# A change to a kernel

A Trainium2 kernel in Tile. Each change is traced through the code before it is run; then its result is given, and at the end why.

## The inputs

From the reference program:

~~~python
D_MODEL = 1024
BATCH = 1
SEQ = 256
DEPTH = 1
MEM_LEN = 256
EPS = 1e-6
CHUNK = 64
SSD_D_INNER = D_MODEL
SSD_HEAD_DIM = 64
SSD_HEADS = SSD_D_INNER // SSD_HEAD_DIM
SSD_GROUPS = 2
SSD_STATE = 128
SSD_CONV = 4
SSD_CONV_CH = SSD_D_INNER + 2 * SSD_GROUPS * SSD_STATE
DT_MIN = 1e-3
DT_MAX = 1e-1
GLA_HEADS = 4
GLA_DK = D_MODEL // 2
GLA_DV = D_MODEL
GLA_HEAD_K = GLA_DK // GLA_HEADS
GLA_HEAD_V = GLA_DV // GLA_HEADS
GLA_GATE_RANK = 16
GLA_TAU = 16.0
XATTN_HEADS = 4
XATTN_HEAD_DIM = D_MODEL // XATTN_HEADS
D_FF = -((-8 * D_MODEL) // (3 * 256)) * 256
IN_SIZES = (SSD_D_INNER, SSD_CONV_CH, SSD_HEADS,
            GLA_DK, GLA_DK, GLA_DV, GLA_DV, GLA_GATE_RANK,
            D_MODEL, D_MODEL)
IN_WIDTH = sum(IN_SIZES)
DEPTH_2 = 2
N_META = 16
N_MIXERS = 2
SB_HEADS = 16
SB_HEAD_DIM = D_MODEL // SB_HEADS
Q_BLOCK = 128
LRU_WIDTH = D_MODEL
LRU_BLOCKS = 8
LRU_BLOCK_DIM = LRU_WIDTH // LRU_BLOCKS
CONV_WIDTH = 4
LRU_C = 8.0
D_FF_2 = 4 * D_MODEL
def setup_inputs(seed=0):
    out = dict(first_inputs(seed))
    for name, value in second_inputs(seed + 1).items():
        if name != "x":
            out[name + "_2"] = value
    return out
def setup_inputs(seed=0):
    import zlib
    import numpy as np
    out = dict(_drawn_inputs(seed))
    spreads = {}
    factors = {'ssd_conv_b': 3.063,
     'ssd_norm': 4.524,
     'gla_b_a': 8.0,
     'gla_norm': 7.939,
     'norm_xattn': 8.0,
     'norm_mem': 8.0,
     'norm_ffn': 3.404,
     'norm_mix_2': 3.08,
     'lru_conv_b_2': 23.107,
     'lru_b_rg_2': 114.941,
     'lru_b_ig_2': 29.187,
     'norm_final_2': 23.511,
     'norm_mlp_2': 4.298}
    for name, (base, spread) in spreads.items():
        noise = np.random.default_rng([zlib.crc32(name.encode()), seed]).standard_normal(out[name].shape)
        drawn = base * np.exp(spread * noise) if base else spread * noise
        out[name] = __import__('jax').numpy.asarray(drawn.astype(out[name].dtype))
    for name, factor in factors.items():
        out[name] = (out[name] * factor).astype(out[name].dtype)
    return out
~~~

## The kernel

This version passes the check below. Parts that the changes do not touch are left out, as marked.

~~~python
from contextlib import ExitStack
import numpy as np
import concourse.bass as bass
from concourse import mybir
F32 = mybir.dt.float32
F32R = mybir.dt.float32r
AF = mybir.ActivationFunctionType
ALU = mybir.AluOpType
AX = mybir.AxisListType
PSUM = bass.MemoryType.PSUM
P = 128
D = 1024
KD = D // P
S = 256
META = 16
T = S + META
# ... lines 17 to 30 left out
VEC = {}
# ... lines 32 to 39 left out
    VEC[_n] = _c
    _c += _w
N_VEC = _c
# ... lines 43 to 48 left out
def constants():
    c = np.zeros((P, N_CON), np.float32)
    i = np.arange(P)
    def put(name, a):
        c[: a.shape[0], CON[name] : CON[name] + a.shape[1]] = a
# ... lines 54 to 58 left out
def selectors():
    i = np.arange(P)
    i2 = np.zeros((P, 16), np.float32)
    i2[:16] = np.eye(16)
    i2[32:48] = np.eye(16)
    def neg(n):
        return np.where(i[:, None] >= np.arange(n)[None, :], NEG, 0.0).astype(np.float32)
    return np.concatenate([i2, neg(144), neg(128), neg(16)], 1)
class Weights:
    def __init__(self, nc, ctx, tc, w, raw=3, parts=5):
        self.nc = nc
        self.w = w
        self.raw_p = ctx.enter_context(tc.tile_pool(name="wraw", bufs=raw))
        self.hi_p = ctx.enter_context(tc.tile_pool(name="whi", bufs=parts))
        self.lo_p = ctx.enter_context(tc.tile_pool(name="wlo", bufs=parts))
        self.ahead_split = parts - 1
        self.ahead_load = parts - 1 + raw
        self.raw = {}
        self.split = {}
        self.loaded = 0
        self.done = 0
        self.order = []
    def load_to(self, n):
        while self.loaded < min(n, N_CHUNKS):
            t = self.raw_p.tile([P, 1024], F32, name="wraw")
# ... lines 84 to 86 left out
    def split_to(self, n):
        while self.done < min(n, N_CHUNKS):
            self.load_to(self.done + 1)
            raw = self.raw.pop(self.done)
            hi = self.hi_p.tile([P, 1024], F32R, name="whi")
            lo = self.lo_p.tile([P, 1024], F32R, name="wlo")
            self.nc.scalar.copy(hi, raw)
            self.nc.vector.tensor_tensor(lo, raw, hi.bitcast(F32), ALU.subtract)
            self.split[self.done] = (hi, lo)
            self.done += 1
    def get(self, *blocks):
        n, c = divmod(len(self.order), 8)
# ... lines 99 to 105 stand in the diff
        s = slice(c * P, (c + len(blocks)) * P)
# ... lines 107 to 132 stand in the diff
    copy = nc.scalar.copy
    tt = nc.vector.tensor_tensor
    ts = nc.vector.tensor_scalar
    stt = nc.vector.scalar_tensor_tensor
    mm = nc.tensor.matmul
    side = Side()
    cp = ctx.enter_context(tc.tile_pool(name="const", bufs=1))
    xs_p = ctx.enter_context(tc.tile_pool(name="xs", bufs=3))
    sm = ctx.enter_context(tc.tile_pool(name="small", bufs=2))
    ps_m = ctx.enter_context(tc.tile_pool(name="ps_m", bufs=4, space=PSUM))
    ps_a = ctx.enter_context(tc.tile_pool(name="ps_a", bufs=4, space=PSUM))
    h = cp.tile([P, KD, T], F32, name="h")
    hR = h[:, :, META:]
    con = cp.tile([P, N_CON], F32, name="con")
    vec = cp.tile([P, N_VEC], F32, name="vec")
    W = Weights(nc, ctx, tc, w)
    nc.sync.dma_start(vec, vecs)
    for k in range(0, KD, 2):
        nc.sync.dma_start(h[:, k : k + 2, META:], xT[:, k : k + 2, :])
        W.load_to(k // 2 + 1)
# ... lines 153 to 156 left out
    def V(name, i=0, rows=slice(0, P)):
        return vec[rows, VEC[name] + i : VEC[name] + i + 1]
    ident = C("ident")
    eps = cp.tile([P, 1], F32, name="eps")
    nc.vector.memset(eps, EPS)
# ... lines 162 to 165 left out
    identR = cp.tile([P, P], F32R, name="identR")
    neg = cp.tile([P, 288], F32R, name="neg")
    def tables(name):
        nc.scalar.preload_act_table_set(name)
    def psum_m():
        return ps_m.tile([P, 512], F32, name="psm")
    def psum_a():
        return ps_a.tile([P, 512], F32, name="psa")
    def show(name, ap):
        if dbg is not None and name in dbg:
            nc.sync.dma_start(dbg[name], ap)
    def flat(ap):
        return ap.rearrange("p a b -> p (a b)")
    class Split:
        def __init__(self, n=T, tiles=KD, pool=None, tag="xs"):
            pool = pool or xs_p
# ... lines 182 to 217 stand in the diff
        mm(ps, lhsT=wl, rhs=xh, start=False, stop=stop)
    def beat():
        if len(W.order) % 4 == 0:
            side.tick()
    def linear(x, cols, evac, n, c0=0, outer=0, mid=None):
        kk = x.hi.shape[1]
        sl = slice(c0, c0 + n)
        groups = [cols[:outer]] if outer else []
        groups += [[c] for c in cols[outer:]]
        i = 0
        for g in groups:
            pss = [psum_m()[:, :n] for _ in g]
# ... lines 230 to 247 stand in the diff
                mm(ps, lhsT=x.hi[:, k, s], rhs=wh, start=k == 0, stop=False)
                mm(ps, lhsT=x.hi[:, k, s], rhs=wl, start=False, stop=False)
                mm(ps, lhsT=x.lo[:, k, s], rhs=wh, start=False, stop=k == KD - 1)
            if k < KD - 1:
                beat()
        for i, ps in enumerate(pss):
            copy(dst[:, i, half * 512 : (half + 1) * 512], ps)
        beat()
    def transpose(ps, src):
        nc.tensor.transpose(ps, src, ident[: src.shape[0], : src.shape[0]])
    def softplus_small(dst, src, temps):
        na, e, u, l, d, q = temps
        stt(na, src, -1.0, src, ALU.mult, ALU.min)
        act(e, na, AF.Exp)
        yield
        ts(u, e, 1.0, None, ALU.add)
        act(l, u, AF.Ln)
        ts(d, u, -1.0, 1e-30, ALU.add, ALU.max)
        nc.vector.reciprocal(d, d)
        yield
        tt(q, l, e, ALU.mult)
        tt(q, q, d, ALU.mult)
        stt(e, u, 1.0, e, ALU.is_equal, ALU.mult)
        tt(q, q, e, ALU.add)
# ... lines 272 to 291 stand in the diff
        def tmp(name, tag="t", bufs=3):
            return wp.tile([P, 260], F32, name=name, tag=tag, bufs=bufs)
        ones512 = p.tile([P, P], F32, name="ones512")
        nc.gpsimd.memset(ones512, 1.0 / 512)
        ones256 = p.tile([P, P], F32, name="ones256")
        nc.gpsimd.memset(ones256, 1.0 / 256)
        hgn = p.tile([P, 2], F32, name="hgn")
# ... lines 299 to 304 left out
        sr = p.tile([P, KD, S], F32, name="sr")
        da = sr[:80, 2, :]
        wa = flat(sr)[:80, :512]
        nc.sync.dma_start(wa[64:80, :], wa2)
# ... lines 309 to 314 stand in the diff
            act(e, b16[:, i, :], AF.Exp, scale=-1.0 / 16)
# ... lines 316 to 327 stand in the diff
        xbc = sp.tile([P, 12, S], F32, name="xbc")
        xt = sp.tile([P, 2, 16, 64], F32, name="xt")
        cb = sp.tile([P, 2, 384], F32, name="cb")
        sz = sp.tile([P, KD, S], F32, name="sz")
        st = sp.tile([48, 384], F32R, name="cst")
        i2 = sp.tile([48, 16], F32R, name="i2")
# ... lines 334 to 347 stand in the diff
            else:
                copy(pad[:, 3 : S + 3], ps)
            convs.append(side.add(conv_rest(i, pad)))
        def conv_rest(i, pad):
            y = tmp("cv", "cv", 2)[:, :S]
            ts(y, pad[:, :S], V("conv_w", i), V("conv_b", i), ALU.mult, ALU.add)
            stt(y, pad[:, 1 : 1 + S], V("conv_w", 12 + i), y, ALU.mult, ALU.add)
            yield
            for j in range(2, 4):
                stt(y, pad[:, j : j + S], V("conv_w", 12 * j + i), y, ALU.mult, ALU.add)
            act(xbc[:, i, :], y, AF.Silu)
        def gates_gen():
            free = [xt.rearrange("p a b c -> p (a b c)")[:48, i * S : (i + 1) * S] for i in range(8)]
            R = cb.rearrange("p a b -> p (a b)")[:16]
            r48 = slice(0, 48)
            v, dt = free[6], free[7]
            ts(v, da[:48], V("dt_bias", 0, r48), None, ALU.add)
            eA = sm.tile([48, 1], F32, name="eA")
            act(eA, V("A_log", 0, r48), AF.Exp)
            yield from softplus_small(dt, v, free[:6])
            yield
            a, msk, cs = free[0], free[1], free[2]
            ts(a, dt, eA, -1.0, ALU.mult, ALU.mult)
# ... lines 371 to 386 left out
        def decay_gen():
            es = []
            for hh in range(4):
                ps = psum_a()[:, :S]
                mm(ps, lhsT=wa[64:80, hh * P : (hh + 1) * P], rhs=da[64:80, :], start=True, stop=True)
                va, e = sz[:, hh, :], sz[:, 4 + hh, :]
                ts(va, ps, V("gla_b_a", hh), None, ALU.add)
                stt(e, va, -1.0, va, ALU.mult, ALU.min)
            yield
            act(flat(sz[:, 4:, :]), flat(sz[:, 4:, :]), AF.Exp)
            yield
            act(flat(sz[:, 4:, :]), flat(sz[:, 4:, :]), AF.Ln, bias=one)
            yield
            msk = tmp("gm")[:, :S]
            nc.gpsimd.memset(msk, 1.0)
            nc.gpsimd.memset(msk.rearrange("p (c l) -> p c l", l=64)[:, :, 0:1], 0.0)
            for hh in range(4):
                va, e = sz[:, hh, :], sz[:, 4 + hh, :]
                stt(va, va, 0.0, e, ALU.min, ALU.subtract)
                nc.vector.tensor_tensor_scan(b16[:, hh, :], msk, va, 0.0, ALU.mult, ALU.add)
                if hh == 1:
                    yield
            bl = b16.rearrange("p a (c l) -> p (a c) l", l=64)[:, :, 63]
            act(dec, bl, AF.Exp, scale=1.0 / 16)
# ... lines 411 to 436 stand in the diff
        def ssd_head():
            for j in range(0, 8, 2):
                for t in range(2):
                    ps = psum_a()
# ... lines 441 to 449 left out
            for g in range(2):
# ... lines 451 to 454 left out
                copy(cb[:, g, P : 2 * P], ps[:, 2 * P : 384])
                copy(cb[:, g, 2 * P :], ps[:, P : 2 * P])
                copy(cb[:, g, :P], ps[:, :P])
                yield
        macc = p.tile([P, 2, S], F32, name="macc")
        ys = Split(S)
        def ssd_pair(j):
# ... lines 462 to 494 left out
            yj = sz[:, j, :]
            t_ = tmp("yy")[:, :S]
            stt(t_, xbc[:, j, :], V("ssd_D", j), yp, ALU.mult, ALU.add)
            tt(yj, t_, yj, ALU.mult)
            yield
            if j % 4 == 0:
                act(macc[:, g, :], yj, AF.Square)
            else:
                t_ = tmp("y2")[:, :S]
                act(t_, yj, AF.Square)
                tt(macc[:, g, :], macc[:, g, :], t_, ALU.add)
        def ssd_norm():
            rs = b16[:, :2, :]
            tables("natural_log_exp_and_others")
            rms(flat(rs), flat(macc), ones512)
            tables("exp_and_others")
            yield
# ... lines 512 to 518 stand in the diff
        for j in range(8):
            side.add(ssd_pair(j))
        rc = [("w_in", OFF["r"] + i * P) for i in range(8)]
        linear(xn, rc, ev_r, S)
        linear(xn, [("w_in", OFF["q"] + i * P) for i in range(4)], ev_q, S)
        linear(xn, [("w_in", OFF["k"] + i * P) for i in range(4)], ev_k, S)
        for half in range(2):
            tok_half(xn, "w_in", OFF["v"] + half * 512, vG, half)
        side.finish()
        side.add(ssd_norm())
        side.finish()
        show("sz", flat(sz))
        ssd.close()
        yg = Split(S)
        def gla_head(hh):
            qd = wp.tile([P, P], F32, name="qd")
            kd = wp.tile([P, P], F32, name="kd")
            nc.vector.tensor_copy(qd[:, :64], qt[:, hh, 128:192])
            ts(qd[:, 64:], qt[:, hh, 192:], dec[:, 4 * hh + 2 : 4 * hh + 3], None, ALU.mult)
            ts(kd[:, :64], kh[:, hh, :64], dec[:, 4 * hh + 1 : 4 * hh + 2], None, ALU.mult)
            nc.vector.tensor_copy(kd[:, 64:], kh[:, hh, 64:128])
            yield
            ps = psum_a()
            mm(ps[:, :P], lhsT=kt[:, hh, :P], rhs=qt[:, hh, :P], start=True, stop=True)
# ... lines 543 to 558 left out
            for c in range(2):
                o = op[:, c * S : (c + 1) * S]
                vc = slice(hh * 256 + c * P, hh * 256 + (c + 1) * P)
# ... lines 562 to 564 left out
            act(b16[:, hh, :], op[:, :S], AF.Square)
            t_ = tmp("o2")[:, :S]
            act(t_, op[:, S:], AF.Square)
            for c in range(2):
                j = 2 * hh + c
                stt(sr[:, j, :], op[:, c * S : (c + 1) * S], hgn[:, c : c + 1], sr[:, j, :], ALU.mult, ALU.mult)
            yield
            tt(b16[:, hh, :], b16[:, hh, :], t_, ALU.add)
        def gla_norm(hp, before=None):
            while before in side.q:
                yield
            rs = macc
            tables("natural_log_exp_and_others")
            rms(flat(rs), flat(b16[:, 2 * hp : 2 * hp + 2, :]), ones256)
            tables("exp_and_others")
            yield
# ... lines 581 to 587 stand in the diff
        kT = mem_p.tile([P, KD, S], F32, name="kTm")
        vM = mem_p.tile([P, 2, D], F32, name="vM")
        nc.sync.dma_start(kT, memT)
        gates_x = ExitStack()
        gp = gates_x.enter_context(tc.tile_pool(name="gates", bufs=1, side="right"))
        gates = gp.tile([P, 16, S], F32, name="gates")
        def ev_gate(i, ps):
            act(gates[:, i, :], ps, AF.Tanh, scale=0.5)
        def mem_norm():
            sq = vM.rearrange("p a b -> p (a b)")
            act(sq, flat(kT), AF.Square)
            yield
            for n in (1024, 512, 256):
                tt(sq[:, :n], sq[:, :n], sq[:, n : 2 * n], ALU.add)
            yield
            rm = sm.tile([P, T], F32, name="rstd", bufs=2)[:, :S]
            tables("natural_log_exp_and_others")
            rms(rm, sq[:, :S], onesD)
            tables("exp_and_others")
            yield
            for k in range(KD):
                stt(kT[:, k, :], kT[:, k, :], V("norm_mem", k), rm, ALU.mult, ALU.mult)
                if k % 2:
                    yield
        for hh in range(4):
            side.add(gla_head(hh))
        side.add(gla_norm(1, side.add(gla_norm(0))))
        side.add(mem_norm())
        gc = [("w_in", OFF["gs"] + i * P) for i in range(16)]
        linear(xn, gc[:13], ev_gate, S)
        side.finish()
        show("sr", flat(sr))
        left.close()
        left = ExitStack()
        p = left.enter_context(tc.tile_pool(name="memx", bufs=1))
        wp = left.enter_context(tc.tile_pool(name="memw", bufs=2))
# ... lines 624 to 630 stand in the diff
        side.finish()
        linear(m, [("w_xkv", i * P) for i in range(8)], lambda i, ps: copy(kT[:, i, :], ps), S)
        tok_half(m, "w_xkv", D, vM, 0)
        mg = Split(S)
        half = {}
        def ev_up(j):
            def ev(i, ps):
                if i == 0:
                    half[0] = wp.tile([P, S], F32, name="m0")
                    stt(half[0], gates[:, j, :], 1.0, ps, ALU.add, ALU.mult)
                else:
# ... lines 642 to 648 stand in the diff
            linear(ys, [("w_up_ssd", j * P)], ev, S)
            linear(yg, [("w_up_gla", j * P)], lambda i, ps: ev(1, ps), S)
        tables("natural_log_exp_and_others")
        n = Split(S)
# ... lines 653 to 660 stand in the diff
        xa = ExitStack()
        p = xa.enter_context(tc.tile_pool(name="xa", bufs=1))
        wp = xa.enter_context(tc.tile_pool(name="xaw", bufs=2))
        qx = p.tile([P, KD, S], F32, name="qx")
        o = Split(S)
        def ev_qx(i, ps):
            tt(qx[:, i, :], ps, rst[1], ALU.mult)
            if i % 2:
                heads.append(side.add(attend(i // 2)))
        def attend(hh):
            pr = wp.tile([P, 2, S], F32, name="pr")
            smx = wp.tile([P, 8], F32, name="smx")
            yield
            ps = psum_a()
            for t in range(2):
                for c in range(2):
                    j = 2 * hh + c
                    mm(
                        ps[:, t * S : (t + 1) * S], lhsT=qx[:, j, t * P : (t + 1) * P], rhs=kT[:, j, :],
# ... lines 680 to 682 left out
            ts(smx[:, 2:4], smx[:, :2], -1.0 / 16, None, ALU.mult)
            yield
            for t in range(2):
                act(
                    pr[:, t, :], ps[:, t * S : (t + 1) * S], AF.Exp, bias=smx[:, 2 + t : 3 + t],
                    scale=1.0 / 16, accum_out=smx[:, 4 + t : 5 + t],
                )
            nc.vector.reciprocal(smx[:, 6:8], smx[:, 4:6])
            for t in range(2):
                ts(pr[:, t, :], pr[:, t, :], smx[:, 6 + t : 7 + t], None, ALU.mult)
# ... lines 693 to 698 left out
            pT = wp.tile([P, 2, S], F32, name="pT")
            copy(flat(pT), ps)
            yield
            while hh >= 2 and not vdone:
                yield
            op = psum_a()
            for c in range(2):
# ... lines 706 to 712 stand in the diff
            rst[1] = mom2.rstd()
        linear(n, [("w_xq", i * P) for i in range(8)], ev_qx, S, outer=3, mid=rstd_x)
        tok_half(m, "w_xkv", D + 512, vM, 1)
        vdone.append(1)
        side.finish(*heads[:3])
        n = Split(S)
# ... lines 719 to 726 stand in the diff
        left.close()
        right.close()
        with tc.tile_pool(name="ff", bufs=1) as p, tc.tile_pool(name="ffw", bufs=2) as wp:
            hid = Split(S, FF // P, p, "hid")
            keep = {}
            def rstd_f():
                rst[2] = mom3.rstd()
                tables("silu_and_others")
            def ev_ff(i, ps):
# ... lines 736 to 767 stand in the diff
        with tc.tile_pool(name="sb", bufs=1) as p, tc.tile_pool(name="sbw", bufs=2) as wp:
            vT = p.tile([P, 3, D], F32, name="vT")
            tri = p.tile([P, P], F32R, name="tri")
            nc.vector.tensor_copy(tri, C("trige"))
            ones = p.tile([P, P], F32R, name="ones")
            nc.vector.tensor_copy(ones, one.to_broadcast([P, P]))
            kpad = [p.tile([P, 384], F32, name=f"kpad{i}") for i in range(3)]
            for t_ in kpad:
# ... lines 776 to 781 stand in the diff
                mm(ps, lhsT=onesD, rhs=acc2.acc, start=True, stop=True)
# ... lines 783 to 790 stand in the diff
            def residual():
                for k in range(KD):
                    tt(hR[:, k, :], hR[:, k, :], rf, ALU.mult)
                    yield
            o = Split(T)
            def v_task(i, t_):
                yield
                pt = psum_m()
                for c in range(2):
                    transpose(pt[:, c * P : (c + 1) * P], t_[:, c * P : (c + 1) * P])
                transpose(pt[:16, 256:384], t_[:, 256:])
                f = slice(i * P, (i + 1) * P)
                copy(vT[:, :2, f], pt[:, :256].rearrange("p (a b) -> p a b", b=P))
                copy(vT[:16, 2, f], pt[:16, 256:384])
                vdone.append(i)
            PARTS = ((0, 144, 0, 128, 272), (144, 288, 128, 128, 272), (288, 416, 0, 0, 128), (416, 432, 256, 256, 272))
            def pair(j, q, k):
                z = [psum_a()[:, :432] for _ in range(2)]
                for lo_, hi_, ks, q0, q1 in PARTS:
                    for i in range(2):
                        hp = slice(64 * i, 64 * i + 64)
# ... lines 812 to 826 left out
                hi = wp.tile([P, 2, 432], F32R, name="sphi")
# ... lines 828 to 832 left out
                for i in range(2):
                    last = S_[i][:, :288].rearrange("p (a b) -> p a b", b=144)[:, :, 128:]
                    for s in (hi, lo):
                        mm(S_[i], lhsT=tri, rhs=s[:, i, :], start=s is hi, stop=False)
                        mm(S_[i][:, :144], lhsT=ones, rhs=s[:, i, 144:288], start=False, stop=False)
                        mm(
                            last, lhsT=ones, rhs=s[:, i, 416:].unsqueeze(1).to_broadcast([P, 2, 16]),
                            start=False, stop=s is lo,
# ... lines 841 to 844 left out
                act(flat(e), flat(e), AF.Exp)
                yield
                while j not in vdone:
                    yield
                op = psum_m()[:, :T]
                f = [slice((2 * j + i) * 64, (2 * j + i) * 64 + 64) for i in range(2)]
# ... lines 851 to 853 left out
                for i in range(2):
                    mm(d[i][:, 128:], lhsT=vT[:, 1, f[i]], rhs=e[:, i, 144:288], start=False, stop=False)
                for i in range(2):
# ... lines 857 to 863 stand in the diff
                if c == 0:
                    qk[0] = wp.tile([P, T], F32, name="sq_")
                    stt(qk[0], ps, 0.125, rst[0], ALU.mult, ALU.mult)
                elif c == 1:
                    tt(kpad[j % 3][:, :T], ps, rst[0], ALU.mult)
                    side.add(pair(j, qk[0], kpad[j % 3]))
                else:
                    t_ = wp.tile([P, T], F32, name="vf")
                    tt(t_, ps, rst[0], ALU.mult)
                    side.add(v_task(j, t_))
            cols = [("w_qkv", c * D + j * P) for j in range(8) for c in range(3)]
            side.width = 3
            linear(n, cols, ev, T, outer=3, mid=factors)
# ... lines 877 to 883 stand in the diff
        mlp(0, n2, mom2, 0, T, put3)
        show("h5", flat(h))
        with tc.tile_pool(name="lru", bufs=1) as p, tc.tile_pool(name="lruw", bufs=2) as wp:
# ... lines 887 to 891 left out
            def lam_task():
                ts(lam[:, 6, :], vec[:, VEC["lam"] : VEC["lam"] + 8], -1.0, None, ALU.mult)
                yield from softplus_small(c8, lam[:, 6, :], [lam[:, i, :] for i in range(6)])
                ts(nc8, c8, 8.0, None, ALU.mult)
                ts(c8, c8, -8.0, None, ALU.mult)
            rg = p.tile([P, KD, T], F32, name="rg")
            iu = p.tile([P, KD, T], F32, name="iu")
            th = p.tile([P, KD, T], F32, name="th")
            gr = p.tile([P, KD, S], F32, name="gr")
            def rstd():
                rst[3] = mom3.rstd()
                tables("sigmoid_and_others")
            def ev_rec(i, ps):
                pad = wp.tile([P, T + 3], F32, name="lpad", bufs=3)
                nc.gpsimd.memset(pad[:, :3], 0.0)
                tt(pad[:, 3:], ps, rst[3], ALU.mult)
                side.add(rec(i, pad))
            def rec(i, pad):
                u = wp.tile([P, T], F32, name="u", bufs=3)
                ts(u, pad[:, :T], V("lconv_w", i), V("lconv_b", i), ALU.mult, ALU.add)
                for j in range(1, 4):
                    stt(u, pad[:, j : j + T], V("lconv_w", 8 * j + i), u, ALU.mult, ALU.add)
                yield
                pr, pi = psum_a()[:, :T], psum_a()[:, :T]
                mm(pr, lhsT=gw[:, i, :], rhs=u, start=True, stop=True)
                mm(pi, lhsT=gw[:, 8 + i, :], rhs=u, start=True, stop=True)
                yield
                act(rg[:, i, :], pr, AF.Sigmoid, bias=V("b_rg", i))
                act(iu[:, i, :], pi, AF.Sigmoid, bias=V("b_ig", i))
                act(th[:, i, :], rg[:, i, :], AF.Tanh, scale=nc8[:, i : i + 1])
                tt(iu[:, i, :], iu[:, i, :], u, ALU.mult)
            def ev_gate(i, ps):
                tt(gr[:, i, :], ps, rst[3][:, META:], ALU.mult)
            y = Split(S)
            def recur():
                tables("exp_and_others")
                for i in range(8):
                    t_ = wp.tile([P, T], F32, name="lt")
                    act(rg[:, i, :], rg[:, i, :], AF.Exp, scale=c8[:, i : i + 1])
                    act(t_, rg[:, i, :], AF.Square)
                    stt(th[:, i, :], t_, 1.0, th[:, i, :], ALU.add, ALU.mult)
                    if i % 2:
                        yield
                tables("sqrt_and_others")
# ... lines 936 to 943 left out
            tables("natural_log_exp_and_others")
            side.add(lam_task())
            side.width = 2
            linear(n3, [("w_lin", D + i * P) for i in range(8)], ev_rec, T, outer=3, mid=rstd)
            side.finish()
            side.add(recur())
            linear(n3, [("w_lin", i * P) for i in range(8)], ev_gate, S, META)
            side.finish()
            tables("gelu_apprx_tanh_and_others")
# ... lines 953 to 973 stand in the diff
            tt(ot[:, k : k + 2, :], hR[:, k : k + 2, :], r_.unsqueeze(1).to_broadcast([P, 2, S]), ALU.mult)
            nc.sync.dma_start(out[k * P : (k + 2) * P, :].rearrange("(a p) t -> p a t", p=P), ot[:, k : k + 2, :])
    def mlp(li, n, mom, c0, cnt, after):
        with tc.tile_pool(name=f"mlp{li}", bufs=1) as p, tc.tile_pool(name="mlpw", bufs=2) as wp:
            hid = Split(cnt, FF2 // P, p, "hid2")
            rst = {}
            def rstd():
                rst[0] = mom.rstd()
# ... lines 982 to 993 stand in the diff
    assert len(W.order) == N_BLOCKS
    return W.order
def layout(i):
    f = np.float32
    def feat(a):
        a = np.asarray(a, f).reshape(-1, a.shape[-1])
        return np.concatenate([r.reshape(-1, P).T for r in a], axis=1)
# ... lines 1001 to 1005 left out
    def tokens(a):
        return np.ascontiguousarray(np.asarray(a, f).T.reshape(KD, P, -1).transpose(1, 0, 2))
    cols = {
        "norm_mix": feat(i["norm_mix"]), "conv_w": feat(i["ssd_conv_w"][0, :, 0, :]),
        "conv_b": feat(i["ssd_conv_b"]), "ssd_D": feat(np.repeat(i["ssd_D"], 64, axis=1)),
        "ssd_norm": feat(i["ssd_norm"]), "gla_b_a": feat(i["gla_b_a"]), "gla_norm": feat(i["gla_norm"]),
        "norm_xattn": feat(i["norm_xattn"]), "norm_mem": feat(i["norm_mem"]), "norm_ffn": feat(i["norm_ffn"]),
        "norm_final": feat(i["norm_final"][None]), "norm_mix_2": feat(i["norm_mix_2"]),
        "norm_mlp_2": feat(i["norm_mlp_2"]), "lconv_w": feat(i["lru_conv_w_2"][0]),
# ... lines 1015 to 1024 left out
def matrices(i):
    w_in = i["w_in"][0]
    dta1 = np.zeros((D, P), np.float32)
# ... lines 1028 to 1053 left out
    for at, (name, r, c) in enumerate(order):
# ... lines 1055 to 1059 left out
~~~

## The check

Each version is built for the chip and then run in the instruction-level simulator with its race detector on. The run must end, and the outputs must be finite and agree with the reference within bounds. A version can fail by a data race, a semaphore race, a deadlock, NaN or inf, wrong values, a read of memory that it has not written, or a refusal by the build. The simulator fills memory that was never written with NaN and refuses most reads of bytes that still belong to an earlier tile. Tile gives a tile its slot at its first write; tiles of one tag take their slots in the order in which the code first writes them, while other ready work may be reordered; a deadlock over slots is found when the kernel is built.

## Change 1, to the kernel above

~~~diff
--- before.py
+++ after.py
@@ -99,7 +99,7 @@
         assert c + len(blocks) <= 8
         if c == 0:
             self.split.pop(n - 1, None)
-            self.split_to(n + 1 + self.ahead_split)
+            self.split_to(min(n + 1 + self.ahead_split, self.done + 2))
             self.load_to(n + 1 + self.ahead_load)
         self.order.extend(blocks)
         hi, lo = self.split[n]
@@ -107,26 +107,39 @@
         return hi[:, s], lo[:, s]
 class Side:
     def __init__(self):
+        self.quick = []
         self.q = []
         self.width = 1
     def add(self, gen):
         self.q.append(gen)
         return gen
-    def step(self, gen):
+    def start(self, gen):
+        if hasattr(gen, "send"):
+            self.quick.append(gen)
+            self.step(self.quick, gen)
+    @staticmethod
+    def step(queue, gen):
         try:
             next(gen)
         except StopIteration:
-            self.q.remove(gen)
+            queue.remove(gen)
     def tick(self):
+        for gen in list(self.quick):
+            self.step(self.quick, gen)
         for gen in self.q[: self.width]:
-            self.step(gen)
+            self.step(self.q, gen)
+    def settle(self):
+        while self.quick:
+            for gen in list(self.quick):
+                self.step(self.quick, gen)
     def finish(self, *gens):
         gens = gens or tuple(self.q)
         while any(g in self.q for g in gens):
             for g in list(self.q):
-                self.step(g)
+                self.step(self.q, g)
                 if g is gens[-1]:
                     break
+        self.settle()
 def body(ctx, tc, w, lruw, vecs, cons, sels, xT, metaT, memT, wa2, out, dbg=None):
     nc = tc.nc
     act = nc.scalar.activation
@@ -182,36 +195,63 @@
             shape = [P, tiles, T if tag == "xs" else n]
             self.hi = pool.tile(shape, F32R, name="sp_hi", tag=tag + "hi")[:, :, :n]
             self.lo = pool.tile(shape, F32R, name="sp_lo", tag=tag + "lo")[:, :, :n]
+            self.late = set(range(tiles))
         def put(self, k, src, scale=None):
             hi, lo = self.hi[:, k, :], self.lo[:, k, :]
             if scale is None:
                 copy(hi, src)
+            else:
+                act(hi, src, AF.Copy, scale=scale)
+            yield
+            if scale is None:
                 tt(lo, src, hi.bitcast(F32), ALU.subtract)
             else:
-                act(hi, src, AF.Copy, scale=scale)
                 stt(lo, src, scale, hi.bitcast(F32), ALU.mult, ALU.subtract)
+            self.late -= set(range(KD * 4)[k]) if isinstance(k, slice) else {k}
+        def need(self, k):
+            if k in self.late:
+                side.settle()
+            assert k not in self.late
     class Moments:
-        def __init__(self, n, tag="acc"):
+        def __init__(self, n):
             self.n = n
-            self.acc = sm.tile([P, T], F32, name="acc", tag=tag, bufs=2 if tag == "acc" else 1)[:, :n]
+            self.acc = sm.tile([P, T], F32, name="acc")[:, :n]
             self.first = True
         def add(self, src):
             if self.first:
                 act(self.acc, src, AF.Square)
                 self.first = False
-            else:
-                sq = sm.tile([P, T], F32, name="sq")[:, : self.n]
-                act(sq, src, AF.Square)
-                tt(self.acc, self.acc, sq, ALU.add)
+                return
+            sq = sm.tile([P, T], F32, name="sq", bufs=3)[:, : self.n]
+            act(sq, src, AF.Square)
+            yield
+            tt(self.acc, self.acc, sq, ALU.add)
         def rstd(self):
+            side.settle()
             out = sm.tile([P, T], F32, name="rstd", bufs=2)[:, : self.n]
             rms(out, self.acc, onesD)
             return out
     def rms(out, acc, ones):
         ps = psum_a()[:, : acc.shape[1]]
         mm(ps, lhsT=ones, rhs=acc, start=True, stop=True)
-        act(out, ps, AF.Ln, bias=eps)
+        root(out, ps, acc)
+    def root(out, ms, t_):
+        act(out, ms, AF.Ln, bias=eps)
         act(out, out, AF.Exp, scale=-0.5)
+        stt(t_, ms, eps, out, ALU.add, ALU.mult)
+        tt(t_, t_, out, ALU.mult)
+        ts(t_, t_, -0.5, 1.5, ALU.mult, ALU.add)
+        tt(out, out, t_, ALU.mult)
+    def both(*gens):
+        gens = list(gens)
+        while gens:
+            for g in list(gens):
+                try:
+                    next(g)
+                except StopIteration:
+                    gens.remove(g)
+            if gens:
+                yield
     def mm3(ps, wh, wl, xh, xl, start, stop):
         mm(ps, lhsT=wh, rhs=xh, start=start, stop=False)
         mm(ps, lhsT=wh, rhs=xl, start=False, stop=False)
@@ -230,18 +270,20 @@
             for k in range(kk):
                 if mid and k == kk - 1 and g is groups[0]:
                     mid()
+                x.need(k)
                 for at, (ps, (name, col)) in enumerate(zip(pss, g)):
                     wh, wl = W.get((name, k * P, col))
                     mm3(ps, wh, wl, x.hi[:, k, sl], x.lo[:, k, sl], k == 0, k == kk - 1)
                     if not (k == kk - 1 and at == len(g) - 1):
                         beat()
             for ps in pss:
-                evac(i, ps)
+                side.start(evac(i, ps))
                 i += 1
             beat()
     def tok_half(x, name, col, dst, half):
         pss = [psum_m() for _ in range(2)]
         for k in range(KD):
+            x.need(k)
             wh, wl = W.get(*[(name, k * P, col + c * P) for c in range(4)])
             for i, ps in enumerate(pss):
                 s = slice(i * P, (i + 1) * P)
@@ -272,20 +314,29 @@
         stt(dst, src, 0.0, q, ALU.max, ALU.add)
     def block1():
         tables("natural_log_exp_and_others")
-        copy(identR, ident)
         x = Split(S)
         mom = Moments(S)
         for k in range(KD):
-            x.put(k, hR[:, k, :], V("norm_mix", k))
-            mom.add(hR[:, k, :])
+            for _ in x.put(k, hR[:, k, :], V("norm_mix", k)):
+                pass
+            if k == 3:
+                W.split_to(1)
         rst = {}
         xn = Split(S)
+        def moments():
+            for k in range(0, KD, 2):
+                yield from both(mom.add(hR[:, k, :]), mom.add(hR[:, k + 1, :]))
+                yield
+        def rstd_0():
+            side.finish()
+            rst[0] = mom.rstd()
+            side.add(normed_x())
         def normed_x():
-            rst[0] = mom.rstd()
             for k in range(KD):
-                t_ = sm.tile([P, T], F32, name="sq")[:, :S]
+                t_ = sm.tile([P, T], F32, name="sq", bufs=3)[:, :S]
                 stt(t_, hR[:, k, :], V("norm_mix", k), rst[0], ALU.mult, ALU.mult)
-                xn.put(k, t_)
+                side.start(xn.put(k, t_))
+                yield
         left = ExitStack()
         p = left.enter_context(tc.tile_pool(name="gla", bufs=1))
         wp = left.enter_context(tc.tile_pool(name="mixw", bufs=2))
@@ -309,6 +360,7 @@
         def ev_q(i, ps):
             e = tmp("eq")[:, :S]
             act(e, b16[:, i, :], AF.Exp, scale=1.0 / 16)
+            yield
             stt(qt[:, i, :], ps, 128.0 ** -0.5, e, ALU.mult, ALU.mult)
         def ev_k(i, ps):
             e = tmp("ek")[:, :S]
@@ -316,12 +368,15 @@
             eh = tmp("eh")[:, :S]
             bc = b16[:, i, :].rearrange("p (c l) -> p c l", l=64)
             tt(eh.rearrange("p (c l) -> p c l", l=64), bc[:, :, 63:64].to_broadcast([P, 4, 64]), bc, ALU.subtract)
+            yield
             act(eh, eh, AF.Exp, scale=1.0 / 16)
             tt(kt[:, i, :], ps, e, ALU.mult)
+            yield
             tt(kh[:, i, :], ps, eh, ALU.mult)
         def ev_r(i, ps):
             t_ = tmp("rt")[:, :S]
             act(t_, ps, AF.Tanh, scale=0.5)
+            yield
             stt(sr[:, i, :], t_, 1.0, ps, ALU.add, ALU.mult)
         ssd = ExitStack()
         sp = ssd.enter_context(tc.tile_pool(name="ssd", bufs=1))
@@ -334,14 +389,17 @@
         colT = sp.tile([P, 80], F32, name="colT")
         sel = xt.rearrange("p a b c -> p (a b c)")[:, :304]
         nc.sync.dma_start(sel, sels)
-        nc.vector.tensor_copy(i2, sel[:48, :16])
-        nc.vector.tensor_copy(neg, sel[:, 16:])
-        nc.vector.tensor_scalar(hgn, vec[:, VEC["gla_norm"] : VEC["gla_norm"] + 2], 0.5, None, ALU.mult)
-        convs = []
+        def prepare():
+            copy(i2, sel[:48, :16])
+            copy(neg, sel[:, 16:])
+            copy(identR, ident)
+            ts(hgn, vec[:, VEC["gla_norm"] : VEC["gla_norm"] + 2], 0.5, None, ALU.mult)
+            yield
+        convs, CONVS = [], 3
         def conv(i, ps, deferred=False):
-            while sum(g in side.q for g in convs) > 0:
+            while sum(g in side.q for g in convs) > CONVS - 1:
                 side.tick()
-            pad = tmp("pad", "pad", 2)
+            pad = tmp("pad", "pad", CONVS)
             nc.gpsimd.memset(pad[:, :3], 0.0)
             if deferred:
                 tt(pad[:, 3 : S + 3], ps, rst[0], ALU.mult)
@@ -411,26 +469,25 @@
         def head(i, ps):
             if i == 0:
                 tt(da, ps[:80], rst[0][:80], ALU.mult)
+                side.add(prepare())
+                side.add(decay_gen())
                 side.add(gates_gen())
-                side.add(decay_gen())
-                side.width = 2
-                side.tick()
             else:
-                conv(7 + i, ps, True)
+                conv(xo[i - 1], ps, True)
         def ev_z(i, ps):
             act(sz[:, i, :], ps, AF.Silu)
+        xo = [8, 9, 10, 11, 0, 1]
         xc = [("w_in", OFF["xbc"] + i * P) for i in range(12)]
         zc = [("w_in", OFF["z"] + i * P) for i in range(8)]
-        linear(x, [("dta1", 0)] + xc[8:10], head, S, outer=3, mid=normed_x)
-        linear(xn, xc[10:], lambda i, ps: conv(10 + i, ps), S)
+        side.add(moments())
+        side.width = 2
+        linear(x, [("dta1", 0)] + [xc[i] for i in xo], head, S, outer=3, mid=rstd_0)
+        side.finish()
+        tables("silu_and_others")
         for i in range(8):
-            linear(xn, [xc[i]], lambda _, ps: conv(i, ps), S)
-            if i == 1:
-                side.finish()
-                tables("silu_and_others")
-            if i >= 2:
-                linear(xn, [zc[i - 2]], lambda _, ps: ev_z(i - 2, ps), S)
-        linear(xn, zc[6:], lambda i, ps: ev_z(6 + i, ps), S)
+            if i < 6:
+                linear(xn, [xc[2 + i]], lambda _, ps: conv(2 + i, ps), S)
+            linear(xn, [zc[i]], lambda _, ps: ev_z(i, ps), S)
         side.finish()
         show("xbc", flat(xbc))
         tables("exp_and_others")
@@ -512,7 +569,7 @@
             for j in range(0, 8, 2):
                 for i in range(j, j + 2):
                     stt(sz[:, i, :], sz[:, i, :], V("ssd_norm", i), rs[:, i // 4, :], ALU.mult, ALU.mult)
-                ys.put(slice(j, j + 2), sz[:, j : j + 2, :])
+                side.start(ys.put(slice(j, j + 2), sz[:, j : j + 2, :]))
                 yield
         side.width = 2
         first = side.add(ssd_head())
@@ -581,7 +638,7 @@
             for hh in range(2 * hp, 2 * hp + 2):
                 s2 = sr[:, 2 * hh : 2 * hh + 2, :]
                 tt(s2, s2, rs[:, hh % 2, :].unsqueeze(1).to_broadcast([P, 2, S]), ALU.mult)
-                yg.put(slice(2 * hh, 2 * hh + 2), s2)
+                side.start(yg.put(slice(2 * hh, 2 * hh + 2), s2))
                 yield
         right = ExitStack()
         mem_p = right.enter_context(tc.tile_pool(name="memkv", bufs=1, side="right"))
@@ -624,7 +681,7 @@
         m = Split(S, KD, p, "mem")
         def mem_split():
             for k in range(0, KD, 4):
-                m.put(slice(k, k + 4), kT[:, k : k + 4, :])
+                yield from m.put(slice(k, k + 4), kT[:, k : k + 4, :])
                 yield
         side.add(mem_split())
         linear(xn, gc[13:], lambda i, ps: ev_gate(13 + i, ps), S)
@@ -642,7 +699,8 @@
                     m1 = wp.tile([P, S], F32, name="m1")
                     stt(m1, gates[:, 8 + j, :], 1.0, ps, ALU.add, ALU.mult)
                     tt(m1, m1, half[0], ALU.add)
-                    mg.put(j, m1)
+                    yield
+                    yield from mg.put(j, m1)
             return ev
         for j in range(8):
             ev = ev_up(j)
@@ -653,8 +711,8 @@
         mom2 = Moments(S)
         def ev_o(i, ps):
             stt(hR[:, i, :], ps, 0.5, hR[:, i, :], ALU.mult, ALU.add)
-            n.put(i, hR[:, i, :], V("norm_xattn", i))
-            mom2.add(hR[:, i, :])
+            yield
+            yield from both(n.put(i, hR[:, i, :], V("norm_xattn", i)), mom2.add(hR[:, i, :]))
         linear(mg, [("w_o", i * P) for i in range(8)], ev_o, S, outer=3)
         show("h1", flat(h))
         gates_x.close()
@@ -706,7 +764,8 @@
                 vc = slice(hh * 256 + c * P, hh * 256 + (c + 1) * P)
                 for mt_ in range(2):
                     mm(op[:, c * S : (c + 1) * S], lhsT=vM[:, mt_, vc], rhs=pT[:, mt_, :], start=mt_ == 0, stop=mt_ == 1)
-            o.put(slice(2 * hh, 2 * hh + 2), op.rearrange("p (a b) -> p a b", b=S))
+            yield
+            yield from o.put(slice(2 * hh, 2 * hh + 2), op.rearrange("p (a b) -> p a b", b=S))
         heads, vdone = [], []
         side.width = 2
         def rstd_x():
@@ -719,8 +778,8 @@
         mom3 = Moments(S)
         def ev_xo(i, ps):
             tt(hR[:, i, :], ps, hR[:, i, :], ALU.add)
-            n.put(i, hR[:, i, :], V("norm_ffn", i))
-            mom3.add(hR[:, i, :])
+            yield
+            yield from both(n.put(i, hR[:, i, :], V("norm_ffn", i)), mom3.add(hR[:, i, :]))
         linear(o, [("w_xo", i * P) for i in range(8)], ev_xo, S, outer=3, mid=side.finish)
         show("h2", flat(h))
         xa.close()
@@ -736,32 +795,38 @@
                 t_ = wp.tile([P, S], F32, name="gg" if i % 2 == 0 else "uu")
                 tt(t_, ps, rst[2], ALU.mult)
                 if i % 2 == 0:
+                    keep[0] = t_
+                    yield
                     act(t_, t_, AF.Silu)
-                    keep[0] = t_
                 else:
-                    tt(t_, t_, keep[0], ALU.mult)
-                    hid.put(i // 2, t_)
+                    g = keep[0]
+                    yield
+                    tt(t_, t_, g, ALU.mult)
+                    yield
+                    yield from hid.put(i // 2, t_)
             cols = []
             for i in range(FF // P):
                 cols += [("w_ffn_in", i * P), ("w_ffn_in", FF + i * P)]
             linear(n, cols, ev_ff, S, outer=3, mid=rstd_f)
             tables("natural_log_exp_and_others")
-            n, acc, acc2 = Split(T), Moments(S), Moments(T, "acc2")
+            n, acc, acc2 = Split(T), Moments(S), Moments(T)
             def ev_fo(i, ps):
                 hk = hR[:, i, :]
                 tt(hk, ps, hk, ALU.add)
-                acc.add(hk)
+                yield
+                first = acc.add(hk)
+                for _ in first:
+                    break
                 act(hk, hk, AF.Copy, scale=V("norm_final", i))
-                n.put(i, h[:, i, :], V("norm_mix_2", i))
-                acc2.add(h[:, i, :])
+                yield from both(first, n.put(i, h[:, i, :], V("norm_mix_2", i)), acc2.add(h[:, i, :]))
             linear(hid, [("w_ffn_out", i * P) for i in range(8)], ev_fo, S, outer=3)
         return n, acc, acc2
     def normed(gain, i0):
         n = Split(T)
         mom = Moments(T)
         def put(k):
-            n.put(k, h[:, k, :], V(gain, i0 + k))
-            mom.add(h[:, k, :])
+            yield
+            yield from both(n.put(k, h[:, k, :], V(gain, i0 + k)), mom.add(h[:, k, :]))
         return n, mom, put
     def block2(n, acc, acc2):
         rst = {}
@@ -776,6 +841,7 @@
                 nc.gpsimd.memset(t_[:, T:], 0.0)
             rf = p.tile([P, S], F32, name="rf")
             def factors():
+                side.settle()
                 rms(rf, acc.acc, onesD)
                 r = sm.tile([P, T], F32, name="rstd", bufs=2)
                 ps = psum_a()[:, :T]
@@ -783,8 +849,9 @@
                 nc.vector.tensor_copy(r, ps)
                 for _ in range(2):
                     tt(r[:, META:], r[:, META:], rf, ALU.mult)
-                act(r, r, AF.Ln, bias=eps)
-                act(r, r, AF.Exp, scale=-0.5)
+                f = sm.tile([P, T], F32, name="rstd", bufs=2)
+                root(f, r, acc2.acc)
+                r = f
                 tt(r[:, META:], r[:, META:], rf, ALU.mult)
                 rst[0] = r
                 side.add(residual())
@@ -857,7 +924,8 @@
                     mm(d[i][:, 256:], lhsT=vT[:16, 2, f[i]], rhs=e[:16, i, 416:], start=False, stop=True)
                 for i in range(2):
                     mm(d[i][:, :128], lhsT=vT[:, 0, f[i]], rhs=e[:, i, 288:416], start=True, stop=True)
-                o.put(j, op)
+                yield
+                yield from o.put(j, op)
             qk, vdone = {}, []
             def ev(i, ps):
                 j, c = divmod(i, 3)
@@ -877,7 +945,7 @@
             n2, mom2, put2 = normed("norm_mlp_2", 0)
             def ev_so(i, ps):
                 tt(h[:, i, :], ps, h[:, i, :], ALU.add)
-                put2(i)
+                yield from put2(i)
             linear(o, [("w_so", i * P) for i in range(8)], ev_so, T, outer=3, mid=side.finish)
         show("h4", flat(h))
         n3, mom3, put3 = normed("norm_mix_2", 8)
@@ -953,21 +1021,27 @@
             for i in range(0, 8, 2):
                 act(flat(gr[:, i : i + 2, :]), flat(gr[:, i : i + 2, :]), AF.Gelu_apprx_tanh)
                 tt(gr[:, i : i + 2, :], iu[:, i : i + 2, META:], gr[:, i : i + 2, :], ALU.mult)
-                y.put(slice(i, i + 2), gr[:, i : i + 2, :])
+                for _ in y.put(slice(i, i + 2), gr[:, i : i + 2, :]):
+                    pass
             tables("natural_log_exp_and_others")
             n4 = Split(S)
             mom4 = Moments(S)
             def ev_lo(i, ps):
                 tt(hR[:, i, :], ps, hR[:, i, :], ALU.add)
-                n4.put(i, hR[:, i, :], V("norm_mlp_2", 8 + i))
-                mom4.add(hR[:, i, :])
+                yield
+                yield from both(n4.put(i, hR[:, i, :], V("norm_mlp_2", 8 + i)), mom4.add(hR[:, i, :]))
             linear(y, [("w_lout", i * P) for i in range(8)], ev_lo, S, outer=3)
         show("h6", flat(h))
         mom5 = Moments(S)
         def last(i):
-            mom5.add(hR[:, i, :])
+            yield
+            g = mom5.add(hR[:, i, :])
+            for _ in g:
+                break
             act(hR[:, i, :], hR[:, i, :], AF.Copy, scale=V("norm_final_2", i))
+            yield from g
         mlp(1, n4, mom4, META, S, last)
+        side.settle()
         r_ = mom5.rstd()
         ot = xs_p.tile([P, KD, T], F32, name="ot", tag="xshi")[:, :, :S]
         for k in range(0, KD, 2):
@@ -982,12 +1056,13 @@
             def ev_up(i, ps):
                 t_ = wp.tile([P, T], F32, name="mr")[:, :cnt]
                 stt(t_, ps, 0.0, rst[0], ALU.max, ALU.mult)
+                yield
                 act(t_, t_, AF.Square)
-                hid.put(i, t_)
+                yield from hid.put(i, t_)
             linear(n, [(f"mlp_up{li}", i * P) for i in range(FF2 // P)], ev_up, cnt, outer=3, mid=rstd)
             def ev_dn(i, ps):
                 tt(h[:, i, c0 : c0 + cnt], ps, h[:, i, c0 : c0 + cnt], ALU.add)
-                after(i)
+                yield from after(i)
             linear(hid, [(f"mlp_dn{li}", i * P) for i in range(8)], ev_dn, cnt, outer=3)
     with tc.manual_schedule():
         block2(*block1())
~~~

### Trace

1. The hunks in order, without judgement.
- `W.get`: splitting is capped at `self.done + 2` per chunk; touches `whi`, `wlo`, `wraw`.
- `Side`: a `quick` list, with `start`, `settle` and a static `step`.
- `Split.put` becomes a two-step generator, with a `late` set and `need`. `Moments.add` becomes a generator, tag `sq` goes to 3 buffers, tag `acc2` is dropped.
- `rms` calls a new `root` (a Newton step that overwrites the accumulator); `both` interleaves generators.
- `linear` and `tok_half` call `need`; `linear` starts evacuations with `side.start(evac(i, ps))`.
- block1: `moments`, `rstd_0`, `prepare`, `CONVS = 3` pads, new column order `xo`, and yields in `ev_q`, `ev_k`, `ev_r`.
- `ys`, `yg`, `m`, `mg`, `o`, `n` and `hid` are put through generators; `ev_ff` and `ev_fo` are split into steps.
- block2: `factors` with a second `rstd` tile; `pair` ends in two more steps; `put2`, `ev_lo`, `last`.
- `mlp`: `ev_up` and `ev_dn` become generators; tag `mr` in pool `mlpw`.

2. Splitting cap: can a chunk be missing at `self.split[n]`? `W.split_to(1)` gives done = 1. Get 0 takes min(5, 3) = 3, get 1 takes min(6, 5) = 5, get 2 takes min(7, 7) = 7, and from then on one per chunk. Done always exceeds n. Raw loads run to 8 at get 0, with three slots; raw 7 needs split 4, which get 1 emits, and that split needs only raw 4. Closed.

3. `late` and `need`: can `assert k not in self.late` fire, given that `settle` drives only `quick`? Two inputs are filled from `side.q`. In `linear(o, ... ev_xo, outer=3, mid=side.finish)`, heads 0 to 2 are finished first, so k = 0..5 are present. Head 3 is left near `while hh >= 2 and not vdone` and needs three steps: `op`, the hi copy, the lo subtract. Before k = 6 there are 18 blocks, so `beat` ticks at 4, 8, 12 and 16: four ticks. At k = 7 `mid` finishes the rest. It holds.

4. The same question for `linear(o, [("w_so", ...)])`. Pair 6 is added at i = 19. It gets one tick there, two for each of i = 20..23, and four before k = 6: 13 ticks. Its total step count lies partly in left-out lines; the printed part adds only two, so nothing printed shows a failure. Pair 7 is covered by `mid=side.finish`.

5. New arithmetic: `stt(t_, ms, eps, out, ALU.add, ALU.mult)` has one PSUM tensor input, `out` in SBUF and a [P,1] scalar. The Trainium skill's PSUM page allows a VectorE instruction one PSUM tensor input and does not count pointer scalars. With y = out, the factor is 1.5 − 0.5·(ms+eps)·y², a correct Newton step. The overwritten accumulators (`macc`, `b16` halves, `sq`, `acc2.acc` and the other `Moments` accumulators) have no later printed reader of the old values. In `factors`, `f` and `r` are two `rstd` tiles for two slots. Legal and right.

6. block1 order: `prepare` is added before `gates_gen`, which overwrites the `sel` bytes in `xt`, and the queue is served from its front, so `i2` and `neg` are read out first. `xo[i - 1]` for i = 1..6 gives 8, 9, 10, 11, 0, 1; the later loop covers 2..7. All twelve convolutions and eight z columns appear once. `conv` waits until at most two are queued before taking a third pad, which matches `CONVS` buffers.

7. Tags held across yields, where `outer=3` starts three evacuations with no tick between them.
- `sq`: in `ev_o` evacuation 0 takes none, 1 and 2 take one each: two of three slots. In `ev_fo` the first sum's tile is consumed in the step that makes it, leaving two live. Fine.
- `gg`/`uu` in `ev_ff`: evacuations 0, 1, 2 take gg, uu, gg: two and one, with two slots each. At i = 3 the second uu comes; the first uu ends on the next tick, before i = 5 needs its slot. Fine.
- `m1`: one per 16 blocks, lifetime two ticks. Fine.

8. `mr` in `mlp`. The pool is `tc.tile_pool(name="mlpw", bufs=2)`, and `t_ = wp.tile([P, T], F32, name="mr")` gives no `bufs`, so the tag has two slots. The call is `linear(n, ..., ev_up, cnt, outer=3, mid=rstd)`, so the first group has three columns. Its loop is `for ps in pss: side.start(evac(i, ps))`, and `start` runs each generator only to its first yield:
- evacuation 0: `stt(t_, ps, 0.0, rst[0], ALU.max, ALU.mult)` writes mr0, slot 0, then yields;
- evacuation 1: the same for mr1, slot 1;
- evacuation 2: the same for mr2, which needs slot 0 or 1.
`beat()` comes only after this loop. At that first tick mr0 gets `act(t_, t_, AF.Square)` and the hi copy; at the second tick comes `tt(lo, src, hi.bitcast(F32), ALU.subtract)`, its last reader.

9. Does that merely stall? The mr2 write is `nc.vector.scalar_tensor_tensor`, and the last reader of mr0 is `nc.vector.tensor_tensor`, both on VectorE. In code order VectorE holds stt mr0, stt mr1, stt mr2, then the lo subtracts of mr0 and mr1. stt mr2 waits for the release of mr0 or mr1. Each release waits for a subtract behind stt mr2 in the same queue, and the PSUM page calls the VectorE queue strict FIFO. That is a cycle. Before the change, square, hi and lo of mr0 were all emitted inside evacuation 0, ahead of stt mr1.

10. Could the subtract move ahead? Neither subtract depends on mr2, so a scheduler free to reorder would escape. The body is built under `with tc.manual_schedule():`, and the hand-placed ticks and yields only make sense if emitted order is kept. That reading is likely, but the printed lines do not prove it. No later tick helps: the loop always emits three writes before the first tick. `mlp(0, ...)` meets it first, and `mlp(1, ...)` repeats it.

11. Remaining places. `ev_k` holds `ek` over one tick and `eh` over two, and its next column comes after both; its PSUM tile ends well within four slots. `op` in `pair` lives two ticks longer, beside the three accumulators of the `w_so` group; a later claimant of its slot is released by reads that come before the next weight split, unless the left-out part of `pair` is long. `last` emits its sum within one step, and `side.settle()` precedes `mom5.rstd()`.

12. Weighing: numerics, assertions and the other tags hold. The one fault found is the third `mr` tile of the first up-projection group, with two slots and its release behind it on VectorE. It arises whenever code order is kept, and would be seen at build as a slot deadlock. The forecast is a deadlock; the remaining doubt is whether the builder may reorder VectorE work.

Verdict before the run: it deadlocks (chance of passing: 13 in 100).

### Result

The version deadlocked.

~~~text
DeadlockException: Deadlock detected!
Tile wraw_8815 (needed by I-8816, InstDMACopy from kernel.py::84) is waiting for a slot of tag 'wraw' (without tag= or offset=, a tile's tag is its name) of pool 'wraw' (bufs=3); all of that tag's slots are held by wraw_8701, wraw_8733, wraw_8763.
Tile mr_8802 (needed by I-8803, InstTensorScalarPtr from kernel.py::1058) is waiting for a slot of tag 'mr' (without tag= or offset=, a tile's tag is its name) of pool 'mlpw' (bufs=2); all of that tag's slots are held by mr_8798, mr_8800.
Tile psm_8920 (needed by I-8927, InstMatmult from kernel.py::256) is waiting for a slot of tag 'psm' (without tag= or offset=, a tile's tag is its name) of pool 'ps_m' (bufs=4); all of that tag's slots are held by psm_8696, psm_8810, psm_8848, psm_8884.
If the tiles on a line above must be live at the same time, raise bufs= for their tag or give some of them another tag.
  line 1125, in kernel: with tile.TileContext(nc) as tc, ExitStack() as ctx:
~~~

## Trying a fix

Steps 8 and 9 found it: mr_8802, needed by I-8803, is the third "mr" tile; mr_8798 and mr_8800 hold both mlpw slots. The wraw and psm lines likely wait behind that VectorE write. The three-column first group needs three slots; one edit serves both mlp calls.

~~~diff
--- before.py
+++ after.py
@@ -1055,5 +1055,5 @@
                 rst[0] = mom.rstd()
             def ev_up(i, ps):
-                t_ = wp.tile([P, T], F32, name="mr")[:, :cnt]
+                t_ = wp.tile([P, T], F32, name="mr", bufs=3)[:, :cnt]
                 stt(t_, ps, 0.0, rst[0], ALU.max, ALU.mult)
                 yield
~~~

With three slots the first group writes without waiting; its last subtracts come at the tick after block 28, before the fourth tile at block 32. The extra slot costs 1088 bytes per partition beside about 193 KB of printed tiles, some constants being left out, and should fit. The main risk is a fault hidden in the recurrent block or the second mlp, which this deadlock kept from view. Chance of passing: 80 in 100.

The patched version passed the check.

The run confirms that a third slot for `mr` ends the deadlock and that no second fault stood behind it in the check; the patched version was not run on a chip. It also bears out the guess, marked likely, that the `wraw` and `psm` waits were consequences: the patch left the slots of both tags as they were. The patch cures the fault and keeps every part of the change, at 1088 bytes per partition. No other place to mend is shown.

## Why change 1 failed

The rule, that a tile waits for a slot of its tag to be released, comes from the message. The wait ends only if the release does not itself stand behind the waiting write. Here the third `mr` write and the lo subtracts that would release the first two tiles are all on VectorE, with the write first. A load of `wraw` may be emitted before the split that frees its slot, as step 2 finds, because that split does not normally stand behind the load. Before the change each evacuation emitted the square, the hi copy and the lo subtract at once, ahead of the next evacuation's write, so two slots sufficed.

On a chip. The build stops while the instructions are being ordered, so no program exists and nothing reaches a chip.

The trace in hindsight. The forecast was right. Steps 8 and 9 decided it and hold. The deadlock settles step 10's doubt whether the builder might reorder: it did not escape the cycle. Steps 4 and 11 rested partly on left-out lines of `pair`; the patched version passed with those lines as they were, and with the `gg`/`uu` tags at the two slots each that step 7 had cleared. Step 3 miscounts when it says that two inputs are filled from `side.q`: `xn`, `ys`, `yg` and `m` are filled from it too, through `normed_x`, `ssd_norm`, `gla_norm` and `mem_split`. Its conclusion stands, because a full `side.finish()` precedes the use of each of these.

To carry over. When an evacuation is turned into a generator that stops at a `yield` before its tile's last reader, count how many such generators the caller starts before its next tick, add those still unfinished from before, and compare that with the `bufs` of the tile's tag. Where the count is larger, see whether every last reader that would free a slot stands behind the waiting write, on its engine where `tc.manual_schedule()` keeps the code order, or through a chain of waits: then it deadlocks, and otherwise the write only waits.
